# A change to a kernel

A Trainium2 kernel in raw Bass. Each change is traced through the code before it is run; then its result is given, and at the end why.

## The inputs

From the reference program:

~~~python
D_MODEL = 2048
BATCH = 1
SEQ = 512
DEPTH = 1
MIX_WIDTH = D_MODEL
ATTN_WIDTH = MIX_WIDTH // 2
LRU_WIDTH = MIX_WIDTH - ATTN_WIDTH
HEAD_DIM = 128
N_ATTN_HEADS = ATTN_WIDTH // HEAD_DIM
N_LRU_BLOCKS = 8
LRU_BLOCK = LRU_WIDTH // N_LRU_BLOCKS
CONV_WIDTH = 4
LRU_C = 8.0
Q_BLOCK = 128
D_FF = -(-8 * D_MODEL // (3 * 256)) * 256
IN_WIDTH = 3 * ATTN_WIDTH + 2 * LRU_WIDTH
RMS_EPS = 1e-6
kernel_name = "hymba_stickbreak_rglru_swiglu_sandwich"
_drawn_inputs = setup_inputs
def setup_inputs(seed: int = 0) -> dict:
    key = jax.random.key(seed)
    ks = jax.random.split(key, 20)
    f32 = jnp.float32
    def normal(k, shape, fan_in):
        return jax.random.normal(k, shape, f32) * (fan_in ** -0.5)
    def gain(k, shape):
        return 1.0 + 0.02 * jax.random.normal(k, shape, f32)
    def small(k, shape):
        return 0.01 * jax.random.normal(k, shape, f32)
    x = jax.random.normal(ks[0], (BATCH, SEQ, D_MODEL), f32)
    u = jax.random.uniform(ks[10], (DEPTH, LRU_WIDTH), f32, 0.9, 0.999)
    a0 = u ** (1.0 / LRU_C)
    lru_lambda = jnp.log(a0) - jnp.log1p(-a0)
    return {
        "x": x,
        "pre_mix_norm": gain(ks[1], (DEPTH, D_MODEL)),
        "post_mix_norm": gain(ks[2], (DEPTH, D_MODEL)),
        "pre_ffn_norm": gain(ks[3], (DEPTH, D_MODEL)),
        "post_ffn_norm": gain(ks[4], (DEPTH, D_MODEL)),
        "w_in": normal(ks[5], (DEPTH, D_MODEL, IN_WIDTH), D_MODEL),
        "conv_w": normal(ks[6], (DEPTH, CONV_WIDTH, LRU_WIDTH), CONV_WIDTH),
        "conv_b": small(ks[7], (DEPTH, LRU_WIDTH)),
        "w_rgate": normal(ks[8], (DEPTH, N_LRU_BLOCKS, LRU_BLOCK, LRU_BLOCK), LRU_BLOCK),
        "b_rgate": small(ks[9], (DEPTH, LRU_WIDTH)),
        "w_igate": normal(ks[11], (DEPTH, N_LRU_BLOCKS, LRU_BLOCK, LRU_BLOCK), LRU_BLOCK),
        "b_igate": small(ks[12], (DEPTH, LRU_WIDTH)),
        "lru_lambda": lru_lambda,
        "attn_out_norm": gain(ks[13], (DEPTH, ATTN_WIDTH)),
        "lru_out_norm": gain(ks[14], (DEPTH, LRU_WIDTH)),
        "w_out": normal(ks[15], (DEPTH, MIX_WIDTH, D_MODEL), MIX_WIDTH),
        "w_ffn_gate": normal(ks[16], (DEPTH, D_MODEL, D_FF), D_MODEL),
        "w_ffn_up": normal(ks[17], (DEPTH, D_MODEL, D_FF), D_MODEL),
        "w_ffn_down": normal(ks[18], (DEPTH, D_FF, D_MODEL), D_FF),
    }
def setup_inputs(seed=0):
    import zlib
    import numpy as np
    out = dict(_drawn_inputs(seed))
    spreads = {}
    factors = {'post_mix_norm': 3.351,
     'pre_ffn_norm': 3.552,
     'post_ffn_norm': 17.421,
     'b_rgate': 26.828,
     'b_igate': 8.0,
     'attn_out_norm': 15.42,
     'lru_out_norm': 16.86}
    for name, (base, spread) in spreads.items():
        noise = np.random.default_rng([zlib.crc32(name.encode()), seed]).standard_normal(out[name].shape)
        drawn = base * np.exp(spread * noise) if base else spread * noise
        out[name] = __import__('jax').numpy.asarray(drawn.astype(out[name].dtype))
    for name, factor in factors.items():
        out[name] = (out[name] * factor).astype(out[name].dtype)
    return out
~~~

## The kernel

This version passes the check below. Parts that the changes do not touch are left out, as marked.

~~~python
from contextlib import ExitStack
import concourse.bass as bass
from concourse import mybir
F32 = mybir.dt.float32
F32R = mybir.dt.float32r
ALU = mybir.AluOpType
ACT = mybir.ActivationFunctionType
AX_X = mybir.AxisListType.X
P = 128
HEADS = 8
PARAMS = 8
EPS = 1e-6
# ... lines 13 to 15 left out
class Steps:
    def __init__(self, engine, semaphore):
        self.engine, self.semaphore = engine, semaphore
        self.before, self.here = 0, 0
    def __call__(self, instruction):
        self.here += 1
        instruction.then_inc(self.semaphore, 1)
        self.engine.wait_ge(self.semaphore, self.before + self.here)
    def loop(self, index, first, per_pass):
        self.start = self.before + self.here
        self.before, self.here = index * per_pass + (self.start - first * per_pass), 0
    def end(self, passes, per_pass):
        assert self.here == per_pass, (self.here, per_pass)
        self.before, self.here = self.start + passes * per_pass, 0
def decoder_layer(nc, x, col_gains, g_post_mix, g_post_ffn, w_in, lru_params, w_rgate,
                  w_igate, w_out, w_gate, w_up, w_down, out):
    SEQ, D = x.shape
    TB = SEQ // P
    KT = D // P
    W = D // HEADS // 2
    HALF = D // 2
    NC = 512
    NN = D // NC
    KC = NC // P
    CH = KC * NC
    GROUPS = w_gate.shape[1] // NC
    SCALE = float(W) ** -0.5
    assert W == P and CH == KT * P and SEQ == 512 and KT == 16
    C_OUT = 5 * HEADS
    C_FFN = C_OUT + NN * (KT // KC)
    C_LAST = C_FFN + 12 * GROUPS
# ... lines 47 to 49 left out
    with ctx:
        def sb(name, shape, dt=F32, stack=ctx):
            return stack.enter_context(nc.sbuf_tensor(name, shape, dt))
        def sem(name):
            return ctx.enter_context(nc.semaphore(name))
        bank = [ctx.enter_context(nc.psum_tensor(f"bank{i}", [P, 512], F32)) for i in range(3)]
        scores3 = ctx.enter_context(nc.psum_tensor("scores3", [P, 3, 512], F32))
        bank += [scores3[:, i, :] for i in range(3)]
        bank += [ctx.enter_context(nc.psum_tensor(f"bank{i}", [P, 512], F32)) for i in (6, 7)]
        bank = [b[:, :] for b in bank]
        z_all = scores3[:, :, :].rearrange("p a b -> p (a b)")
        SET_A = [bank[i] for i in (0, 1, 2, 7)]
        SET_B = [bank[i] for i in (3, 4, 5, 6)]
        BABA, ABAB = [SET_B, SET_A] * 2, [SET_A, SET_B] * 2
# ... lines 64 to 70 stand in the diff
        act_hi = sb("act_hi", [P, KT, SEQ], F32R)
        act_lo = sb("act_lo", [P, KT, SEQ], F32R)
        ident = sb("ident", [P, P])
        ones = sb("ones", [P, P])
        gains = sb("gains", [P, 3, KT])
        in_gain, y_gain, ffn_gain = (gains[:, n, :] for n in range(3))
        stat = sb("stat", [P, 64])
        sums = stat[:, 0:4 * TB].rearrange("p (t n) -> p t n", n=4)
        total, mean_sq, root, rstd = (stat[:, 16 + 4 * n:20 + 4 * n] for n in range(4))
        half_mean, half_root, half_rstd = ([stat[:, 32 + 8 * n + 4 * w:36 + 8 * n + 4 * w] for w in range(2)]
                                           for n in range(3))
        with ExitStack() as head:
            x_in = sb("x_in", [P, TB, D], stack=head)
            square0 = sb("square0", [P, 2, NC], stack=head)
            diag0 = sb("diag0", [P, TB, P], stack=head)
        with ExitStack() as mix:
            sb("over_x_in", [P, TB, D], stack=mix)
            sb("over_square0", [P, 2, NC], stack=mix)
            sb("over_diag0", [P, TB, P], stack=mix)
            row_scale = sb("row_scale", [P, SEQ], stack=mix)
        with ExitStack() as mix:
            y_raw = sb("y_raw", [P, KT, SEQ], stack=mix)
# ... lines 93 to 95 left out
            prm_all = sb("prm_all", [P, HEADS, PARAMS + 2], stack=mix)
# ... lines 97 to 121 left out
            gelu_t = sb("gelu_t", [P, SEQ], stack=mix)
            ya_t = sb("ya_t", [P, SEQ], stack=mix)
        with ExitStack() as tail:
            mixed = sb("mixed", [P, TB, D], stack=tail)
            resid = sb("resid", [P, TB, D], stack=tail)
            square = sb("square", [P, NC], stack=tail)
            row_scale2 = sb("row_scale2", [P, SEQ], stack=tail)
            with ExitStack() as mid:
                gain1 = sb("gain1", [P, D], stack=mid)
                diag2 = sb("diag2", [P, TB, P], stack=mid)
            with ExitStack() as ffn:
                h_hi = sb("h_hi", [P, KC, SEQ], F32R, stack=ffn)
                h_lo = sb("h_lo", [P, KC, SEQ], F32R, stack=ffn)
                h_raw = sb("h_raw", [P, KC, SEQ], stack=ffn)
            with ExitStack() as end:
# ... lines 137 to 142 stand in the diff
        chunk_used = sem("chunk_used")
        x_loaded = [sem(f"x_loaded{n}") for n in range(4)]
        gains_loaded = sem("gains_loaded")
        consts_ready = sem("consts_ready")
        coef_ready = sem("coef_ready")
        squared = sem("squared")
        mean_ready = sem("mean_ready")
        root_ready = sem("root_ready")
        rstd_ready = sem("rstd_ready")
        turned = sem("turned")
        turned_hi = sem("turned_hi")
        turned_lo = sem("turned_lo")
        diag_ready = sem("diag_ready")
        row_sums = sem("row_sums")
# ... lines 157 to 179 left out
        ya_stored = sem("ya_stored")
# ... lines 181 to 191 left out
        yl_ready = sem("yl_ready")
        yl_stored = sem("yl_stored")
        y_hi = sem("y_hi")
# ... lines 195 to 198 left out
        mixed_squared = sem("mixed_squared")
        mixed_scaled = sem("mixed_scaled")
        last_out = sem("last_out")
        resid_loaded = sem("resid_loaded")
        gain1_loaded = sem("gain1_loaded")
# ... lines 204 to 211 left out
        down_out = sem("down_out")
        gain3_loaded = sem("gain3_loaded")
        part_scaled = sem("part_scaled")
        block_scaled = sem("block_scaled")
        last_scaled = sem("last_scaled")
        stored = sem("stored")
        act_steps = sem("act_steps")
        dve_steps = sem("dve_steps")
        pool_steps = sem("pool_steps")
        final_ready = [sem(f"final_ready{n}") for n in range(4)]
        block = ctx.enter_context(nc.Block())
        def rows(w, r0, c0):
            return w[bass.ds(r0, NC), bass.ds(c0, NC)].rearrange("(k p) n -> p k n", p=P)
        def lead(c0):
            return w_in[:, bass.ds(c0, P)].rearrange("(k p) n -> p k n", p=P)
        @block.sync
        def _(sp):
            def load(half, off, src, k):
                if not (isinstance(half, int) and 2 * half + off < 2):
                    sp.wait_ge(split_ready, 2 * half + off - 1)
                dst = w_raw[:, off % 2, :].rearrange("p (k n) -> p k n", k=k)
                sp.dma_start(dst, src).then_inc(raw_loaded[off % 2], 16)
            def load_gates(h, slot):
                for n, w in enumerate((w_rgate, w_igate)):
                    sp.dma_start(gate_w[:, slot, n, :], w[bass.ds(h, 1)].rearrange("a c d -> (a c) d"))\
                        .then_inc(gate_w_loaded[slot], 16)
            x_rows = x.rearrange("(t p) d -> p t d", p=P)
# ... lines 239 to 247 stand in the diff
            def head_pair(half, h0, last):
                for u in range(2):
                    h = h0 + u
                    for j in range(5):
                        off = 5 * u + 2 + j
                        if j < 3:
                            load(half, off, lead(h * P + (j + 2) * HALF), KT)
                        elif not (last and u == 1):
                            load(half, off, lead((h + 1) * P + (j - 3) * HALF), KT)
                        else:
                            load(half, off, rows(w_out, FIRST_KC[j - 3] * NC, 0), KC)
                        if j == 2 and not (isinstance(h, int) and h in (0, HEADS - 1)):
# ... lines 260 to 262 left out
            with sp.Fori(1, HEADS // 2 - 1) as t:
                head_pair(5 * t, 2 * t, False)
            head_pair(5 * (HEADS // 2 - 1), HEADS - 2, True)
            for c in range(C_OUT + 2, C_FFN):
                n, kc = divmod(c - C_OUT, KC)
                load(c // 2, c % 2, rows(w_out, (FIRST_KC[kc] if n == 0 else kc) * NC, n * NC), KC)
                if c >= C_OUT + 6 and c < C_OUT + 10:
                    q = c - C_OUT - 6
                    if q == 0:
                        sp.wait_ge(rstd_ready, 2)
                        sp.dma_start(gain1[:, :], g_post_mix.partition_broadcast(P)).then_inc(gain1_loaded, 16)
                    sp.dma_start(resid[:, q, :], x_rows[:, q, :]).then_inc(resid_loaded, 16)
# ... lines 275 to 288 left out
            sp.wait_ge(h_lo_ready, KC * GROUPS)
            sp.dma_start(gain3[:, :], g_post_ffn.partition_broadcast(P)).then_inc(gain3_loaded, 16)
            for tb in range(TB):
                sp.wait_ge(final_ready[tb], 1)
                sp.dma_start(out[tb * P:(tb + 1) * P, :], mixed[:, tb, :]).then_inc(stored, 16)
            sp.wait_ge(stored, 16 * TB)
        @block.tensor
        def _(pe):
# ... lines 297 to 301 left out
            def column_tile(half, off, ps, first=False):
                pe.wait_ge(split_ready, 2 * half + off + 1)
                for kt in range(KT):
                    if first:
                        pe.wait_ge(turned_lo, max(kt, 8) + 1)
# ... lines 307 to 316 left out
            for kt in range(KT):
                if kt % 4 == 0:
                    pe.wait_ge(x_loaded[kt // 4], 16)
                if kt >= 8:
                    pe.wait_ge(turned_lo, kt - 7)
# ... lines 322 to 424 left out
            def row_blocks(half, off, lhs, k0, banks, start, stop, free=None, inputs=None, sem_each=None):
                pe.wait_ge(split_ready, 2 * half + off + 1)
                for tb in range(TB):
# ... lines 428 to 437 left out
                    if sem_each is not None:
                        mm.then_inc(sem_each, 1)
                if sem_each is None:
                    mm.then_inc(chunk_used, 1)
            def token_sums(which, bnk):
                pe.wait_ge((ya_stored, yl_stored)[which], HEADS)
# ... lines 444 to 447 left out
            def free_first(tb, c):
                if c == 0:
                    if tb == 1:
                        pe.wait_ge(ri_ready, 2 * HEADS)
                    if tb == 2:
                        pe.wait_ge(g_out, HEADS)
                elif c == 1:
                    if tb == 3:
                        pe.wait_ge(ya_ready, HEADS)
                        token_sums(0, bank[6])
                        pe.wait_ge(mean_ready, 2)
                elif c == KC:
                    pe.wait_ge(mix_a, tb + 1)
                    if tb == 3:
                        token_sums(1, bank[7])
                        pe.wait_ge(mean_ready, 3)
# ... lines 464 to 479 left out
            def into_ffn(half, off, banks, kcs, early=False):
                for kc in kcs:
                    pe.wait_ge(split_ready, 2 * half + off + kc + 1)
                    slot = (off + kc) % 2
                    for f in range(KC):
                        for k in range(KC):
                            at = k * NC + f * P
                            mm = products(banks[f], (w_hi[:, slot, at:at + P], w_lo[:, slot, at:at + P]),
                                          (act_hi[:, KC * kc + k, :], act_lo[:, KC * kc + k, :]),
# ... lines 489 to 492 left out
            def turn_quarter(q):
                for k in range(4):
                    kt = 4 * q + k
                    pe.wait_ge(resid_ready, TB * (q + 1))
                    if q >= 1:
                        pe.wait_ge(turned_lo, KT + kt - 3)
                    turn(resid, kt, SET_B[k])
            F = C_FFN // 2
            pe.wait_ge(mix_b, TB * NN)
            turn_quarter(0)
            turn_quarter(1)
            for kc in range(KC):
                pe.wait_ge(turned_lo, KT + 4 * kc + 4)
                if kc == 0:
                    pe.wait_ge(mix_a, TB * NN)
                into_ffn(F, 0, SET_A, [kc])
                if kc < 2:
                    turn_quarter(kc + 2)
                if kc == 2:
                    across(1, diag2, SET_B[0])
            pe.wait_ge(row_scale_ready, 1)
            into_ffn(F, 4, SET_B, range(KC), True)
            def down(half, off, i, sets, free, is_last=False):
                for n in range(NN):
                    free(n)
                    row_blocks(half, off + n, (h_hi, h_lo), 0, sets[n], True, True,
                               inputs=(lambda k: pe.wait_ge(h_lo_ready, KC * i + k + 1)) if n == 0 else None,
                               sem_each=last_out if is_last and n == NN - 1 else None)
            def group(half, i, first=False):
                if first:
                    pe.wait_ge(gate_scaled, KC)
                else:
                    pe.wait_ge(down_out, TB * NN * (i - 1))
                into_ffn(half, 0, SET_A, range(KC))
                def free(n):
# ... lines 528 to 531 left out
                    if n >= 2:
                        pe.wait_ge(down_out, TB * NN * (i - 1) + TB * (n - 1))
                down(half, 4, i - 1, BABA, free)
                pe.wait_ge(down_out, TB * NN * (i - 1) + TB * 3)
                into_ffn(half, 8, SET_B, range(KC), True)
            group(F + 4, 1, True)
            with pe.Fori(2, GROUPS) as i:
                group(F - 2 + 6 * i, i)
            def free(n):
                if n == 0:
                    pe.wait_ge(down_out, TB * NN * (GROUPS - 1))
                if n == 1:
                    pe.wait_ge(h_made, KC * GROUPS)
                if n >= 2:
                    pe.wait_ge(down_out, TB * NN * (GROUPS - 1) + TB * (n - 1))
            down((C_LAST - 4) // 2, 0, GROUPS - 1, ABAB, free, True)
        def until_used(engine, half, off, after_w_out=False):
            if isinstance(half, int):
                c = 2 * half + off
                if c == C_FFN - 1:
                    engine.wait_ge(last_out, TB)
                else:
# ... lines 554 to 559 stand in the diff
            def high(half, off, kc=None, in_ffn=False):
                act.wait_ge(raw_loaded[off % 2], 16 * (half + off // 2 + 1))
                if not (isinstance(half, int) and 2 * half + off < 2):
                    until_used(act, half, off - 2, in_ffn)
                if kc is None:
                    nc.scalar.activation(w_hi[:, off % 2, :], w_raw[:, off % 2, :], ACT.Copy)\
                        .then_inc(hi_ready, 1)
                    return
                for k in range(KC):
                    cols, row = slice(k * NC, (k + 1) * NC), KC * kc + k
                    ins = nc.scalar.activation(w_hi[:, off % 2, cols], w_raw[:, off % 2, cols], ACT.Copy,
                                               scale=ffn_gain[:, row:row + 1])
                ins.then_inc(hi_ready, 1)
            def copy_high(dst, src, done, **scale):
                nc.scalar.activation(dst, src, ACT.Copy, **scale).then_inc(done, 1)
            def take_root(n):
# ... lines 576 to 585 stand in the diff
                    step(nc.scalar.activation(square0[:, 0, :], x_in[:, tb, q * NC:(q + 1) * NC], ACT.Square,
# ... lines 587 to 598 stand in the diff
            def q_high(h):
                if not (isinstance(h, int) and h == 0):
                    act.wait_ge(scores_ready, h)
                act.wait_ge(q_out, h + 1)
# ... lines 603 to 610 stand in the diff
                nc.scalar.activation(r_t[:, :], bank[banks[0]], ACT.Sigmoid, bias=prm[:, u, 5:6])\
                    .then_inc(ri_ready, 1)
                nc.scalar.activation(i_t[:, :], bank[banks[1]], ACT.Sigmoid, bias=prm[:, u, 6:7])\
                    .then_inc(ri_ready, 1)
            def decay(h, u):
                act.wait_ge(ri_ready, 2 * h + 2)
                nc.scalar.activation(u_t[:, :], r_t[:, :], ACT.Tanh, scale=prm[:, u, 8:9]).then_inc(ua_ready, 1)
                nc.scalar.activation(a_t[:, :], r_t[:, :], ACT.Exp, scale=prm[:, u, 9:10]).then_inc(ua_ready, 1)
                act.wait_ge(v2_ready, h + 1)
                nc.scalar.activation(d_t[:, :], d_t[:, :], ACT.Sqrt).then_inc(mult_ready, 1)
            PER_HEAD = 2
            def head_of(half, h0, u, last=False):
                h, off = h0 + u, 5 * u
                first = isinstance(h, int) and h == 0
                high(half, off + 3)
# ... lines 626 to 628 left out
                copy_high(k_hi[:, :], qk_t[:, :], k_hi_ready)
                high(half, off + 4)
# ... lines 631 to 635 left out
                nc.scalar.activation(soft[:, :], soft[:, :], ACT.Ln, bias=1.0).then_inc(smooth_ready, 1)
# ... lines 637 to 651 left out
                nc.scalar.activation(soft[:, 512:SC], z_all[:, 512:SC], ACT.Exp).then_inc(weight_ready, 1)
                act.wait_ge(logd_ready, h + 1)
                nc.scalar.activation(soft[:, 0:512], soft[:, 0:512], ACT.Exp).then_inc(weight_ready, 1)
# ... lines 655 to 657 left out
                nc.scalar.activation(gelu_t[:, :], gelu_t[:, :], ACT.Gelu_apprx_tanh).then_inc(gelu_ready, 1)
# ... lines 659 to 662 left out
                else:
                    for n in range(KC, 2 * KC):
                        y_high(n)
                    high(half, off + 7)
# ... lines 667 to 670 left out
            high(0, 2)
            head_of(0, 0, 0)
            head_of(0, 0, 1)
            with act.Fori(1, HEADS // 2 - 1) as t:
# ... lines 675 to 677 left out
            step.end(HEADS // 2 - 2, 2 * PER_HEAD)
            t = HEADS // 2 - 1
            head_of(5 * t, 2 * t, 0)
            head_of(5 * t, 2 * t, 1, True)
# ... lines 682 to 693 stand in the diff
            F = C_FFN // 2
            for c in range(C_OUT + 2, C_FFN):
                n, j = divmod(c - C_OUT, KC)
                high((c + 1) // 2, (c + 1) % 2, 0 if c + 1 == C_FFN else None)
                if j == (3 if n == 0 else 2):
                    until_used(act, (c - 1) // 2, (c - 1) % 2)
                    act.wait_ge(rstd_ready, 1)
                    act.wait_ge(y_lo, KT)
                    for tb in range(TB):
                        nc.scalar.activation(mixed[:, tb, n * NC:(n + 1) * NC], SET_A[tb], ACT.Copy,
                                             scale=half_rstd[0][:, tb:tb + 1]).then_inc(mix_a, 1)
                if n == 1 and j == 0:
                    half_roots(1)
# ... lines 707 to 716 stand in the diff
                    copy_high(act_hi[:, kt, :], SET_B[kt % 4], turned_hi)
            turned_high(0)
# ... lines 719 to 732 stand in the diff
                    nc.scalar.activation(h_raw[:, f, :], h_raw[:, f, :], ACT.Silu).then_inc(silu_ready, 1)
            def h_high(i):
                for f in range(KC):
                    act.wait_ge(h_made, KC * i + f + 1)
                    copy_high(h_hi[:, f, :], h_raw[:, f, :], h_hi_ready)
            high(F, 4, 0)
            high(F, 5, 1)
            silu(0)
            high(F, 6, 2)
            high(F, 7, 3)
            high(F, 8, 0)
            h_high(0)
            def group(half, i, last=False):
                for c in range(12):
                    nxt = c + 1
                    kc = nxt % 4 if nxt < 4 or nxt >= 8 else None
                    if nxt == 12:
                        kc = None if last else 0
                    high(half, nxt, kc, True)
# ... lines 752 to 754 left out
            with act.Fori(1, GROUPS - 1) as i:
                group(F - 2 + 6 * i, i)
            half = F - 2 + 6 * (GROUPS - 1)
            group(half, GROUPS - 1, True)
            before = TB * NN * (GROUPS - 1)
            for n in range(NN):
# ... lines 761 to 777 stand in the diff
            SUB = ALU.subtract
            def low(half, off, kc=None):
                dve.wait_ge(hi_ready, 2 * half + off + 1)
                s = off % 2
                if kc is None:
                    nc.vector.tensor_tensor(w_lo[:, s, :], w_raw[:, s, :], w_hi[:, s, :].bitcast(F32), SUB)\
                        .then_inc(split_ready, 1)
                    return
                for k in range(KC):
                    cols, row = slice(k * NC, (k + 1) * NC), KC * kc + k
                    ins = nc.vector.scalar_tensor_tensor(
                        out=w_lo[:, s, cols], in0=w_raw[:, s, cols], scalar=ffn_gain[:, row:row + 1],
                        in1=w_hi[:, s, cols].bitcast(F32), op0=ALU.mult, op1=SUB)
                ins.then_inc(split_ready, 1)
            def rest(dst, src, high_part, done):
                nc.vector.tensor_tensor(dst, src, high_part.bitcast(F32), SUB).then_inc(done, 1)
            def mean(dst, src, n):
                nc.vector.tensor_scalar(dst, src, 1.0 / n, EPS, ALU.mult, ALU.add).then_inc(mean_ready, 1)
            def diagonal(diag, n):
                dve.wait_ge(root_ready, n)
                step(nc.vector.reciprocal(rstd, root))
                for tb in range(TB):
                    ins = nc.vector.tensor_scalar(diag[:, tb, :], ident[:, :], rstd[:, tb:tb + 1], None,
                                                  ALU.mult)
                ins.then_inc(diag_ready, 1)
            dve.wait_ge(consts_ready, 1)
            dve.wait_ge(gains_loaded, 32)
            for kt in range(KT):
                dve.wait_ge(turned_hi, kt + 1)
                nc.vector.scalar_tensor_tensor(out=act_lo[:, kt, :], in0=bank[kt % 8],
# ... lines 808 to 814 stand in the diff
                    part = x_in[:, tb, q * NC:(q + 1) * NC]
# ... lines 816 to 825 stand in the diff
                nc.vector.tensor_tensor(dst, bnk, row_scale[:, :], ALU.mult).then_inc(done, 1)
            def q_scaled(half, off):
                until_used(dve, half, off)
                nc.vector.scalar_tensor_tensor(out=qk_t[:, :], in0=bank[0], scalar=SCALE,
                                               in1=row_scale[:, :], op0=ALU.mult, op1=ALU.mult)\
                    .then_inc(q_out, 1)
            def q_low(h):
                dve.wait_ge(q_hi_ready, h + 1)
                rest(q_lo[:, :], qk_t[:, :], q_hi[:, :], q_ready)
# ... lines 835 to 841 stand in the diff
            def half_mean_of(which, bnk):
                dve.wait_ge(ssq_ready, which + 1)
                mean(half_mean[which], bnk[:, 0:TB], HALF)
            def half_scale(which):
# ... lines 846 to 852 stand in the diff
            step(nc.vector.tensor_scalar(pos, pos, LRU_C, None, ALU.mult))
            nc.vector.tensor_scalar(neg, pos, -1.0, None, ALU.mult).then_inc(coef_ready, 1)
            step(nc.vector.memset(xs[:, 0:CONV - 1], 0.0))
            dve.wait_ge(consts_ready, 2)
            q_low(0)
            low(0, 2)
            PER_HEAD = 9
            def head_of(half, h0, u, last=False):
# ... lines 861 to 866 left out
                low(half, off + 3)
# ... lines 868 to 878 left out
                nc.vector.tensor_tensor(soft_d, soft_d, later[:, :].unsqueeze(1).broadcast_to([P, TB, P]),
                                        ALU.mult).then_inc(soft_ready, 1)
# ... lines 881 to 891 left out
                for k in range(1, CONV):
                    ins = nc.vector.scalar_tensor_tensor(out=xc[:, :], in0=xs[:, k:k + SEQ],
# ... lines 894 to 897 left out
                    else:
                        ins.then_inc(xc_ready, 1)
                until_used(dve, half, off + 4)
                if not first:
                    dve.wait_ge(yl_stored, h)
# ... lines 903 to 923 left out
                if not first:
                    dve.wait_ge(ya_stored, h)
# ... lines 926 to 931 left out
                step(nc.vector.tensor_scalar(d_t[:, :], u_t[:, :], 1.0, None, ALU.add))
                step(nc.vector.reciprocal(d_t[:, :], d_t[:, :]))
                nc.vector.scalar_tensor_tensor(out=d_t[:, :], in0=u_t[:, :], scalar=2.0, in1=d_t[:, :],
                                               op0=ALU.mult, op1=ALU.mult).then_inc(v2_ready, 1)
                step(nc.vector.tensor_tensor(i_t[:, :], i_t[:, :], xc[:, :], ALU.mult))
                dve.wait_ge(mult_ready, h + 1)
                step(nc.vector.tensor_tensor(i_t[:, :], i_t[:, :], d_t[:, :], ALU.mult))
                step(nc.vector.tensor_tensor_scan(u_t[:, :], a_t[:, :], i_t[:, :], 0.0, ALU.mult, ALU.add))
                dve.wait_ge(gelu_ready, h + 1)
                nc.vector.tensor_tensor(gelu_t[:, :], u_t[:, :], gelu_t[:, :], ALU.mult).then_inc(yl_ready, 1)
            head_of(0, 0, 0)
            head_of(0, 0, 1)
            with dve.Fori(1, HEADS // 2 - 1) as t:
                step.loop(t, 1, 2 * PER_HEAD)
                head_of(5 * t, 2 * t, 0)
                head_of(5 * t, 2 * t, 1)
            step.end(HEADS // 2 - 2, 2 * PER_HEAD)
# ... lines 949 to 954 stand in the diff
                nc.vector.scalar_tensor_tensor(out=mixed[:, tb, cols], in0=SET_B[tb],
                                               scalar=half_rstd[1][:, tb:tb + 1], in1=mixed[:, tb, cols],
                                               op0=ALU.mult, op1=ALU.add).then_inc(mix_b, 1)
# ... lines 958 to 960 left out
            F = C_FFN // 2
            for c in range(C_OUT + 2, C_FFN):
                n, j = divmod(c - C_OUT, KC)
                low((c + 1) // 2, (c + 1) % 2, 0 if c + 1 == C_FFN else None)
                if n == 1 and j == 0:
                    half_mean_of(1, bank[7])
                    half_scale(1)
                    dve.wait_ge(rstd_ready, 2)
                if n >= 1 and j == 0:
# ... lines 970 to 992 stand in the diff
                                                   op0=ALU.mult, op1=ALU.add).then_inc(resid_ready, 1)
            def turned_rest(q):
                for kt in range(4 * q, 4 * q + 4):
                    dve.wait_ge(turned_hi, KT + kt + 1)
                    rest(act_lo[:, kt, :], SET_B[kt % 4], act_hi[:, kt, :], turned_lo)
# ... lines 998 to 1000 left out
            low(F, 1, 1)
            add_mixed(2)
            turned_rest(1)
# ... lines 1004 to 1014 stand in the diff
                until_used(dve, half, off, True)
                for f in range(KC):
                    nc.vector.tensor_tensor(h_raw[:, f, :], SET_A[f], row_scale2[:, :], ALU.mult)\
                        .then_inc(gate_scaled, 1)
            def h_make(i, half, off):
                dve.wait_ge(silu_scaled, KC * (i + 1))
                for f in range(KC):
# ... lines 1022 to 1025 left out
                    nc.vector.tensor_tensor(h_raw[:, f, :], SET_B[f], h_raw[:, f, :], ALU.mult)\
# ... lines 1027 to 1029 left out
            def add_down(half, off, n, banks, first=False):
                until_used(dve, half, off, True)
                for tb in range(TB):
                    to = mixed[:, tb, n * NC:(n + 1) * NC]
                    if first:
                        nc.vector.tensor_copy(to, banks[tb]).then_inc(down_out, 1)
                    else:
                        nc.vector.tensor_tensor(to, banks[tb], to, ALU.add).then_inc(down_out, 1)
# ... lines 1038 to 1042 left out
            low(F, 7, 3)
            low(F, 8, 0)
            h_make(0, F, 7)
            def group(half, i, first=False, last=False):
                for c in range(12):
                    nxt = c + 1
                    kc = nxt % 4 if nxt < 4 or nxt >= 8 else None
                    if nxt == 12:
                        kc = None if last else 0
                    if c == 4:
                        gate_out(i, half, 3)
                    low(half, nxt, kc)
# ... lines 1055 to 1057 left out
            group(F + 4, 1, True)
            with dve.Fori(2, GROUPS - 1) as i:
                group(F - 2 + 6 * i, i)
            half = F - 2 + 6 * (GROUPS - 1)
            group(half, GROUPS - 1, False, True)
# ... lines 1063 to 1088 stand in the diff
            step(nc.gpsimd.memset(ident[:, :], 0.0))
            step(nc.gpsimd.memset(ones[:, :], 1.0))
# ... lines 1091 to 1104 left out
            pool.wait_ge(coef_ready, 4)
            def store(h, which, src, done):
                at = y_raw[:, bass.ds(h + HEADS * which, 1), :].rearrange("p a n -> p (a n)")
                step(nc.gpsimd.tensor_copy(at, src))
                step(nc.gpsimd.tensor_tensor(sq_t[:, :], src, src, ALU.mult))
                nc.gpsimd.tensor_tensor(ssq[:, which, :], ssq[:, which, :], sq_t[:, :], ALU.add)\
                    .then_inc(done, 1)
            def params(h, u):
                nc.gpsimd.tensor_copy(prm[:, u, :], prm_all[:, bass.ds(h, 1), :]
                                      .rearrange("p a n -> p (a n)")).then_inc(params_ready, 1)
            def head_of(h, u, more):
                pool.wait_ge(ya_ready, h + 1)
                store(h, 0, ya_t[:, :], ya_stored)
                pool.wait_ge(yl_ready, h + 1)
                store(h, 1, gelu_t[:, :], yl_stored)
# ... lines 1120 to 1123 left out
            with pool.Fori(0, HEADS // 2 - 1) as t:
                step.loop(t, 0, 8)
                head_of(2 * t, 0, True)
                head_of(2 * t + 1, 1, True)
# ... lines 1128 to 1142 stand in the diff
                    pool.wait_ge(silu_ready, KC * i + f + 1)
                    nc.gpsimd.tensor_tensor(h_raw[:, f, :], h_raw[:, f, :], row_scale2[:, :], ALU.mult)\
                        .then_inc(silu_scaled, 1)
# ... lines 1146 to 1156 stand in the diff
    import numpy as np
    import concourse.bacc as bacc
    from concourse.bass_utils import run_bass_kernel_spmd
# ... lines 1160 to 1164 left out
    arrays = {
# ... lines 1166 to 1170 left out
        "lru_params": params.reshape(PARAMS, HEADS, P).transpose(2, 1, 0),
# ... lines 1172 to 1186 left out
~~~

## The check

Each version is built for the chip and then run in the instruction-level simulator with its race detector on. The run must end, and the outputs must be finite and agree with the reference within bounds. A version can fail by a data race, a semaphore race, a deadlock, NaN or inf, wrong values, a read of memory that it has not written, or a refusal by the build. The simulator fills memory that was never written with NaN and refuses most reads of bytes that still belong to an earlier tile.

## Change 1, to the kernel above

~~~diff
--- before.py
+++ after.py
@@ -64,7 +64,6 @@
         FIRST_KC = (0, 2, 1, 3)
         Y_ORDER = [KC * kc + k for kc in FIRST_KC for k in range(KC)]
         GATE_BANKS, LAST_GATE_BANKS = (3, 4), (7, 1)
-        POOL_BLOCKS = (0, 2)
         w_raw = sb("w_raw", [P, 2, CH])
         w_hi = sb("w_hi", [P, 2, CH], F32R)
         w_lo = sb("w_lo", [P, 2, CH], F32R)
@@ -137,6 +136,7 @@
                 sb("over_h_hi", [P, KC, SEQ], F32R, stack=end)
                 sb("over_h_lo", [P, KC, SEQ], F32R, stack=end)
                 gain3 = sb("gain3", [P, D], stack=end)
+        last_cols = w_raw[:, 0, :].rearrange("p (t n) -> p t n", t=TB)
         raw_loaded = [sem(f"raw_loaded{n}") for n in range(2)]
         hi_ready = sem("hi_ready")
         split_ready = sem("split_ready")
@@ -239,9 +239,10 @@
             sp.dma_start(gains[:, :, :], col_gains).then_inc(gains_loaded, 16)
             sp.dma_start(prm_all[:, :, 0:PARAMS], lru_params).then_inc(gains_loaded, 16)
             for q in range(4):
+                if q == 3:
+                    load(0, 0, lead(0), KT)
                 cols = slice(q * NC, (q + 1) * NC)
                 sp.dma_start(x_in[:, :, cols], x_rows[:, :, cols]).then_inc(x_loaded[q], 16)
-            load(0, 0, lead(0), KT)
             load(0, 1, lead(HALF), KT)
             load_gates(0, 0)
             load_gates(1, 1)
@@ -554,6 +555,8 @@
                     engine.wait_ge(chunk_used, c + 1 - (c >= C_FFN))
             else:
                 engine.wait_ge(chunk_used, 2 * half + off + (0 if after_w_out else 1))
+        def y_source(ft):
+            return gelu_t[:, :] if ft == KT - 1 else y_raw[:, ft, :]
         @block.scalar
         def _(act):
             step = Steps(act, act_steps)
@@ -576,10 +579,16 @@
                 act.wait_ge(mean_ready, n)
                 nc.scalar.activation(root, mean_sq, ACT.Sqrt).then_inc(root_ready, 1)
             act.wait_ge(gains_loaded, 32)
+            lam = prm_all[:, :, PARAMS - 1]
+            pos, neg = prm_all[:, :, PARAMS], prm_all[:, :, PARAMS + 1]
+            step(nc.scalar.activation(pos, lam, ACT.Abs))
+            step(nc.scalar.activation(pos, pos, ACT.Exp, scale=-1.0))
+            step(nc.scalar.activation(pos, pos, ACT.Ln, bias=1.0))
+            nc.scalar.activation(neg, lam, ACT.Relu, scale=-1.0).then_inc(coef_ready, 1)
             for kt in range(KT):
                 act.wait_ge(turned, kt + 1)
                 copy_high(act_hi[:, kt, :], bank[kt % 8], turned_hi, scale=in_gain[:, kt:kt + 1])
-                if kt == 12:
+                if kt == 11:
                     high(0, 0)
             for q in range(4):
                 for tb in range(2):
@@ -587,12 +596,6 @@
                                               accum_out=sums[:, tb, q:q + 1]))
             high(0, 1)
             take_root(1)
-            lam = prm_all[:, :, PARAMS - 1]
-            pos, neg = prm_all[:, :, PARAMS], prm_all[:, :, PARAMS + 1]
-            step(nc.scalar.activation(pos, lam, ACT.Abs))
-            step(nc.scalar.activation(pos, pos, ACT.Exp, scale=-1.0))
-            step(nc.scalar.activation(pos, pos, ACT.Ln, bias=1.0))
-            nc.scalar.activation(neg, lam, ACT.Relu, scale=-1.0).then_inc(coef_ready, 1)
             act.wait_ge(consts_ready, 2)
             copy_high(tri_neg[:, :], made[:, 0, :], coef_ready)
             copy_high(ones_neg[:, :], made[:, 1, :], coef_ready)
@@ -603,8 +606,11 @@
                 copy_high(q_hi[:, :], qk_t[:, :], q_hi_ready)
             def y_high(n):
                 ft = Y_ORDER[n]
-                act.wait_ge(ya_stored if ft < HEADS else yl_stored, ft % HEADS + 1)
-                copy_high(act_hi[:, ft, :], y_raw[:, ft, :], y_hi, scale=y_gain[:, ft:ft + 1])
+                if ft == KT - 1:
+                    act.wait_ge(yl_ready, HEADS)
+                else:
+                    act.wait_ge(ya_stored if ft < HEADS else yl_stored, ft % HEADS + 1)
+                copy_high(act_hi[:, ft, :], y_source(ft), y_hi, scale=y_gain[:, ft:ft + 1])
             def gate_values(h, u, banks=GATE_BANKS):
                 act.wait_ge(gates_ready, h + 1)
                 act.wait_ge(params_ready, h + 1)
@@ -682,12 +688,18 @@
             def half_roots(which):
                 act.wait_ge(mean_ready, which + 2)
                 nc.scalar.activation(half_root[which], half_mean[which], ACT.Sqrt).then_inc(root_ready, 1)
-            def square_of(tb, n, made_before, before):
+            def square_of(tb, n, made_before, before, source=None):
                 act.wait_ge(*made_before)
                 if before + TB * n + tb > 0:
                     act.wait_ge(mixed_squared, before + TB * n + tb)
-                nc.scalar.activation(square[:, :], mixed[:, tb, n * NC:(n + 1) * NC], ACT.Square,
+                if source is None:
+                    source = mixed[:, tb, n * NC:(n + 1) * NC]
+                nc.scalar.activation(square[:, :], source, ACT.Square,
                                      accum_out=sums[:, tb, n:n + 1]).then_inc(mixed_squared, 1)
+            def root_of(tb, before):
+                act.wait_ge(mixed_squared, before + TB * (NN - 1) + tb + 1)
+                nc.scalar.activation(root[:, tb:tb + 1], sums[:, tb, NN - 1:NN], ACT.Sqrt, scale=1.0 / D,
+                                     bias=mean_sq[:, tb:tb + 1]).then_inc(root_ready, 1)
             half_roots(0)
             for n in range(3 * KC, 4 * KC):
                 y_high(n)
@@ -707,10 +719,11 @@
                 if n >= 1 and j == 1:
                     for tb in range(TB):
                         square_of(tb, n - 1, (mix_b, TB * (n - 1) + tb + 1), 0)
+            act.wait_ge(mean_ready, 4)
             for tb in range(TB):
                 square_of(tb, NN - 1, (mix_b, TB * (NN - 1) + tb + 1), 0)
+                root_of(tb, 0)
             high(F, 1, 1)
-            take_root(4)
             def turned_high(q):
                 for kt in range(4 * q, 4 * q + 4):
                     act.wait_ge(turned, KT + kt + 1)
@@ -719,14 +732,13 @@
             turned_high(1)
             turned_high(2)
             high(F, 2, 2)
-            turned_high(3)
             act.wait_ge(resid_ready, TB * 4)
             for tb in range(TB):
                 nc.scalar.activation(mixed[:, tb, :], resid[:, tb, :], ACT.Square,
                                      accum_out=total[:, tb:tb + 1]).then_inc(squared, 1)
-                if tb == 1:
-                    high(F, 3, 3)
             take_root(5)
+            turned_high(3)
+            high(F, 3, 3)
             def silu(i):
                 for f in range(KC):
                     act.wait_ge(gate_scaled, KC * i + f + 1)
@@ -761,17 +773,17 @@
                 if n < NN - 1:
                     high(half, 13 + n)
                 for tb in range(TB):
-                    square_of(tb, n, (down_out, before + TB * n + tb + 1), TB * NN)
+                    square_of(tb, n, (down_out, before + TB * n + tb + 1), TB * NN,
+                              last_cols[:, tb, :] if n == NN - 1 else None)
                     if n == NN - 1:
-                        act.wait_ge(mean_ready, 6 + tb)
-                        nc.scalar.activation(root[:, tb:tb + 1], mean_sq[:, tb:tb + 1], ACT.Sqrt)\
-                            .then_inc(root_ready, 1)
-                        if tb in POOL_BLOCKS:
-                            act.wait_ge(part_scaled, TB * (NN - 1))
-                            act.wait_ge(last_scaled, tb + 1)
-                            act.wait_ge(rstd_ready, 3 + tb)
-                            nc.scalar.activation(mixed[:, tb, :], mixed[:, tb, :], ACT.Copy,
-                                                 scale=rstd[:, tb:tb + 1]).then_inc(block_scaled, 1)
+                        act.wait_ge(mean_ready, 6)
+                        root_of(tb, TB * NN)
+                    if n == NN - 1 and tb == 1:
+                        act.wait_ge(part_scaled, TB * (NN - 1))
+                        act.wait_ge(last_scaled, 1)
+                        act.wait_ge(rstd_ready, 3)
+                        nc.scalar.activation(mixed[:, 0, :], mixed[:, 0, :], ACT.Copy,
+                                             scale=rstd[:, 0:1]).then_inc(block_scaled, 1)
         @block.vector
         def _(dve):
             step = Steps(dve, dve_steps)
@@ -808,7 +820,7 @@
                                                scalar=in_gain[:, kt:kt + 1],
                                                in1=act_hi[:, kt, :].bitcast(F32),
                                                op0=ALU.mult, op1=SUB).then_inc(turned_lo, 1)
-                if kt == 13:
+                if kt == 11:
                     low(0, 0)
             for q in range(4):
                 for tb in range(2, TB):
@@ -816,10 +828,11 @@
                     step(nc.vector.tensor_tensor_reduce(out=square0[:, 1, :], in0=part, in1=part, scale=1.0,
                                                         scalar=0.0, op0=ALU.mult, op1=ALU.add,
                                                         accum_out=sums[:, tb, q:q + 1]))
-            dve.wait_ge(act_steps, 8)
+            dve.wait_ge(act_steps, 11)
             step(nc.vector.reduce_sum(total, sums, AX_X))
             mean(mean_sq, total, D)
             diagonal(diag0, 1)
+            low(0, 1)
             dve.wait_ge(row_sums, 1)
             step(nc.vector.tensor_copy(row_scale[:, :], bank[7]))
             def scaled_out(dst, bnk, done):
@@ -835,7 +848,7 @@
             def y_low(n):
                 ft = Y_ORDER[n]
                 dve.wait_ge(y_hi, n + 1)
-                nc.vector.scalar_tensor_tensor(out=act_lo[:, ft, :], in0=y_raw[:, ft, :],
+                nc.vector.scalar_tensor_tensor(out=act_lo[:, ft, :], in0=y_source(ft),
                                                scalar=y_gain[:, ft:ft + 1],
                                                in1=act_hi[:, ft, :].bitcast(F32),
                                                op0=ALU.mult, op1=SUB).then_inc(y_lo, 1)
@@ -846,7 +859,6 @@
                 dve.wait_ge(root_ready, which + 2)
                 nc.vector.reciprocal(half_rstd[which], half_root[which]).then_inc(rstd_ready, 1)
             q_scaled(0, 0)
-            low(0, 1)
             pos, neg = prm_all[:, :, PARAMS], prm_all[:, :, PARAMS + 1]
             dve.wait_ge(coef_ready, 1)
             step(nc.vector.tensor_tensor(pos, pos, neg, ALU.add))
@@ -949,6 +961,10 @@
             t = HEADS // 2 - 1
             head_of(5 * t, 2 * t, 0)
             head_of(5 * t, 2 * t, 1, True)
+            def mean_but_last(count):
+                dve.wait_ge(mixed_squared, count)
+                step(nc.vector.reduce_sum(total, sums[:, :, 0:NN - 1], AX_X))
+                mean(mean_sq, total, D)
             def add_lru(n, tb):
                 cols = slice(n * NC, (n + 1) * NC)
                 dve.wait_ge(mix_a, TB * n + tb + 1)
@@ -970,23 +986,17 @@
                     until_used(dve, (c - 1) // 2, (c - 1) % 2)
                     for tb in range(TB):
                         add_lru(n - 1, tb)
-            dve.wait_ge(gain1_loaded, 16)
+                if c == C_FFN - 2:
+                    mean_but_last(TB * (NN - 1))
             for tb in range(TB):
                 dve.wait_ge(last_out, tb + 1)
                 add_lru(NN - 1, tb)
-            dve.wait_ge(mixed_squared, TB * NN)
-            step(nc.vector.reduce_sum(total, sums, AX_X))
-            mean(mean_sq, total, D)
-            last = slice((NN - 1) * NC, NN * NC)
-            for tb in range(TB):
-                ins = nc.vector.tensor_tensor(mixed[:, tb, last], mixed[:, tb, last], gain1[:, last], ALU.mult)
-            step(ins)
-            dve.wait_ge(root_ready, 4)
+            dve.wait_ge(root_ready, 7)
             step(nc.vector.reciprocal(rstd, root))
             dve.wait_ge(resid_loaded, 16 * TB)
-            dve.wait_ge(mixed_scaled, TB * (NN - 1))
             def add_mixed(q):
                 cols = slice(q * NC, (q + 1) * NC)
+                dve.wait_ge(mixed_scaled, TB * (q + 1))
                 for tb in range(TB):
                     nc.vector.scalar_tensor_tensor(out=resid[:, tb, cols], in0=mixed[:, tb, cols],
                                                    scalar=rstd[:, tb:tb + 1], in1=resid[:, tb, cols],
@@ -1004,11 +1014,11 @@
             add_mixed(3)
             turned_rest(2)
             low(F, 2, 2)
+            dve.wait_ge(squared, TB)
+            mean(mean_sq, total, D)
+            diagonal(diag2, 8)
             turned_rest(3)
             low(F, 3, 3)
-            dve.wait_ge(squared, TB)
-            mean(mean_sq, total, D)
-            diagonal(diag2, 5)
             dve.wait_ge(row_sums, 2)
             nc.vector.tensor_copy(row_scale2[:, :], SET_B[0]).then_inc(row_scale_ready, 1)
             def gate_out(i, half, off):
@@ -1063,26 +1073,32 @@
             for n in range(NN - 1):
                 low(half, 13 + n)
                 add_down(half, 12 + n, n, ABAB[n])
-            dve.wait_ge(gain3_loaded, 16)
-            for tb in range(TB):
-                one = slice(tb, tb + 1)
+            def last_sum(tb):
                 dve.wait_ge(last_out, TB + tb + 1)
-                nc.vector.tensor_tensor(mixed[:, tb, last], ABAB[NN - 1][tb], mixed[:, tb, last], ALU.add)\
-                    .then_inc(down_out, 1)
-                dve.wait_ge(mixed_squared, 2 * TB * NN - TB + tb + 1)
-                step(nc.vector.reduce_sum(total[:, one], sums[:, tb, :], AX_X))
-                mean(mean_sq[:, one], total[:, one], D)
-                nc.vector.tensor_tensor(mixed[:, tb, last], mixed[:, tb, last], gain3[:, last], ALU.mult)\
-                    .then_inc(last_scaled, 1)
-                dve.wait_ge(root_ready, 6 + tb)
-                nc.vector.reciprocal(rstd[:, one], root[:, one]).then_inc(rstd_ready, 1)
-                if tb not in POOL_BLOCKS:
-                    dve.wait_ge(rstd_ready, 3 + tb)
-                    dve.wait_ge(last_scaled, tb + 1)
-                    dve.wait_ge(part_scaled, TB * (NN - 1))
-                    nc.vector.scalar_tensor_tensor(out=mixed[:, tb, :], in0=mixed[:, tb, :],
-                                                   scalar=rstd[:, one], in1=resid[:, tb, :],
-                                                   op0=ALU.mult, op1=ALU.add).then_inc(final_ready[tb], 1)
+                nc.vector.tensor_tensor(last_cols[:, tb, :], ABAB[NN - 1][tb],
+                                        mixed[:, tb, (NN - 1) * NC:NN * NC], ALU.add).then_inc(down_out, 1)
+            def last_rstd(tb):
+                dve.wait_ge(root_ready, 9 + tb)
+                nc.vector.reciprocal(rstd[:, tb:tb + 1], root[:, tb:tb + 1]).then_inc(rstd_ready, 1)
+            def add_resid(tb):
+                dve.wait_ge(rstd_ready, 3 + tb)
+                dve.wait_ge(part_scaled, TB * (NN - 1))
+                dve.wait_ge(last_scaled, tb + 1)
+                nc.vector.scalar_tensor_tensor(out=mixed[:, tb, :], in0=mixed[:, tb, :],
+                                               scalar=rstd[:, tb:tb + 1], in1=resid[:, tb, :],
+                                               op0=ALU.mult, op1=ALU.add).then_inc(final_ready[tb], 1)
+            last_sum(0)
+            mean_but_last(2 * TB * NN - TB)
+            last_rstd(0)
+            last_sum(1)
+            last_rstd(1)
+            last_sum(2)
+            add_resid(1)
+            last_sum(3)
+            last_rstd(2)
+            add_resid(2)
+            last_rstd(3)
+            add_resid(3)
         @block.gpsimd
         def _(pool):
             step = Steps(pool, pool_steps)
@@ -1128,15 +1144,15 @@
             step.end(HEADS // 2 - 1, 8)
             head_of(HEADS - 2, 0, False)
             head_of(HEADS - 1, 1, False)
-            def scale_parts(gain, before, done):
-                for n in range(NN - 1):
+            def scale_parts(gain, before, parts, done):
+                for n in range(parts):
                     for tb in range(TB):
                         cols = slice(n * NC, (n + 1) * NC)
                         pool.wait_ge(mixed_squared, before + TB * n + tb + 1)
                         nc.gpsimd.tensor_tensor(mixed[:, tb, cols], mixed[:, tb, cols], gain[:, cols],
                                                 ALU.mult).then_inc(done, 1)
             pool.wait_ge(gain1_loaded, 16)
-            scale_parts(gain1, 0, mixed_scaled)
+            scale_parts(gain1, 0, NN, mixed_scaled)
             pool.wait_ge(row_scale_ready, 1)
             def scale_silu(i):
                 for f in range(KC):
@@ -1146,11 +1162,15 @@
             with pool.Fori(0, GROUPS) as i:
                 scale_silu(i)
             pool.wait_ge(gain3_loaded, 16)
-            scale_parts(gain3, TB * NN, part_scaled)
-            for m, tb in enumerate(POOL_BLOCKS):
-                pool.wait_ge(block_scaled, m + 1)
-                nc.gpsimd.tensor_tensor(mixed[:, tb, :], mixed[:, tb, :], resid[:, tb, :], ALU.add)\
-                    .then_inc(final_ready[tb], 1)
+            scale_parts(gain3, TB * NN, NN - 1, part_scaled)
+            for tb in range(TB):
+                pool.wait_ge(down_out, TB * NN * GROUPS - TB + tb + 1)
+                nc.gpsimd.tensor_tensor(mixed[:, tb, (NN - 1) * NC:NN * NC], last_cols[:, tb, :],
+                                        gain3[:, (NN - 1) * NC:NN * NC], ALU.mult).then_inc(last_scaled, 1)
+                if tb == 1:
+                    pool.wait_ge(block_scaled, 1)
+                    nc.gpsimd.tensor_tensor(mixed[:, 0, :], mixed[:, 0, :], resid[:, 0, :], ALU.add)\
+                        .then_inc(final_ready[0], 1)
 def kernel(x, pre_mix_norm, post_mix_norm, pre_ffn_norm, post_ffn_norm, w_in, conv_w, conv_b,
            w_rgate, b_rgate, w_igate, b_igate, lru_lambda, attn_out_norm, lru_out_norm, w_out,
            w_ffn_gate, w_ffn_up, w_ffn_down):
~~~

### Trace

**Step 1. Hunks in order.**
- `POOL_BLOCKS` is removed. `last_cols` is a view of `w_raw[:, 0, :]`.
- SP: `load(0, 0)` moves before the x load for q=3.
- `y_source`: ft 15 is read from `gelu_t`.
- ACT: the lambda chain moves first, and `high(0, 0)` moves to kt 11. `y_high` waits `yl_ready` for ft 15. `square_of` gains a source. `root_of` is new.
- ACT, FFN entry: `take_root(5)` now precedes `turned_high(3)`.
- ACT tail: block 0 only is scaled, after tb 1.
- DVE: `low(0, 0)` and `low(0, 1)` are earlier, and the `act_steps` wait is 11. `mean_but_last` is new. `add_mixed` waits per quarter. `diagonal(diag2, 8)` moves before `turned_rest(3)`. The tail is rewritten.
- Pool: scales four parts of gain1 and three of gain3, then the last columns, and adds resid for block 0.

**Step 2. Start-up.** `load(0, 0)` has no `split_ready` wait, so SP cannot stall there. ACT's three `step` calls now precede eight squares (4 q × 2 tb), so 3 + 8 = 11 matches `dve.wait_ge(act_steps, 11)`. `prm_all` is covered by `act.wait_ge(gains_loaded, 32)`. The lambda Relu still makes the first `coef_ready` increment. At kt 11, ACT's `high(0, 0)` needs only the DMA, and DVE's `low(0, 0)` needs `hi_ready` 1. `low(0, 1)` follows `diagonal`, which waits `root_ready` 1, and ACT runs `high(0, 1)` before that root. There is no cycle.

**Step 3. Is `gelu_t` still intact when ft 15 is read?** Head 7's last write gives `yl_ready` = 8, which ACT waits for. DVE's `y_low` waits `y_hi`. Pool only reads `gelu_t` in `store(7, 1)`, beside ACT's read.

Does dropping the `yl_stored` wait expose Pool's copy into `y_raw[:, 15]`? `y_raw` and `mixed` are each 8192 fp32 per partition, and the stacks put them over one another. Row 15 is then `mixed[:, 3, 1536:2048]`, written at n=3. The n=0 writes touch rows 0, 4, 8 and 12. Before n=1, `half_roots(1)` waits `mean_ready` 3. That follows `token_sums(1)`, which waits `yl_stored` 8. The resid and gain1 loads wait `rstd_ready` 2, behind the same chain. The n=3 write is therefore ordered.

**Step 4. Counts.** `mean_ready`: 1, halves 2 and 3, `mean_but_last` 4, `squared` 5, last 6. `root_ready`: 1, halves 2 and 3, `root_of` 4 to 7, `take_root(5)` gives 8, tail 9 to 12. The waits 7, 8 and `9 + tb` agree. `rstd_ready`: 1, 2, then 3 to 6, and they agree too.

**Step 5. `mean_but_last`, first use.** It runs at c = C_OUT+14 and waits `mixed_squared` 12. ACT makes the n=2 squares at c = C_OUT+13, from `mix_b` produced at DVE's c = C_OUT+12. That progresses. `mean_sq` = sum of three parts / D + EPS, and `root_of` adds the fourth part times 1/D with bias `mean_sq[:, tb:tb+1]`. The value is right. `sums[:, tb, 3]` is written after `mean_ready` 4. At the second use ACT may write `sums[:, 0, 3]` during the reduce, but the reduce reads columns 0 to 2 only, so the bytes are disjoint.

**Step 6. `add_mixed`.** Pool waits `gain1_loaded` and each square before scaling; `mixed_scaled` reaches 16. DVE waits 4, 8, 12, 16 for q = 0 to 3. The removed `gain1_loaded` wait belonged to DVE's own gain1 multiply, which is gone too.

**Step 7. FFN entry on ACT and DVE.** ACT: `high(F, 2, 2)`, wait `resid_ready` 16, squares, `take_root(5)`, `turned_high(3)`. DVE: `add_mixed(3)`, `turned_rest(2)`, `low(F, 2, 2)`, wait `squared`, mean, `diagonal(diag2, 8)`, `turned_rest(3)`. `resid_ready` 16 comes before DVE waits `squared`, so there is no cycle. `rstd` is rewritten only after `resid_ready` 16 was seen through ACT.

**Step 8. What does PE do with SET_B meanwhile?** After kc=1 it runs `turn_quarter(3)`: kt 12 goes to `SET_B[0]`, which is bank 3, then 13, 14, 15 to the others. At kc=2 it waits `turned_lo` KT+12 = 28, which covers kt up to 11. It then runs `into_ffn(F, 0, SET_A, [2])`, then `across(1, diag2, SET_B[0])`, which writes bank 3 again. The readers of kt 12 in bank 3 are `copy_high(act_hi[:, kt, :], SET_B[kt % 4], turned_hi)` and `rest(act_lo[:, kt, :], SET_B[kt % 4], ...)`. The second gives `turned_lo` 29.

Does anything make `across` wait for 29? Before the change, `diag_ready` came from a diagonal issued after `turned_rest(3)` on the in-order Vector queue, so waiting for diag2 covered those reads. Now the diagonal is issued first. ACT also issues `turned_high(3)` only after `take_root(5)`, so `diag_ready` can rise before either read of bank 3. PE's wait for `turned_lo` 32 stands at kc=3, after `across`. `split_ready` for chunk F+2 comes from `low(F, 2, 2)`, also before those reads.

The body of `across` is left out, so a wait inside it is not visible. On the printed lines, nothing orders its write after the reads.

**Step 9. Consequence.** The Trainium skill's PSUM page says a TensorE write and a ScalarE or VectorE read on one bank and quadrant at once raise a collision, and asks for a semaphore guard by bank. The kc=2 matmuls may delay `across` in practice, which could keep values right, but duration is no ordering and a race detector would not accept it.

**Step 10. `last_cols`.** CH = 2048, so the view is [P, 4, 512]. The last chunks are offsets 12 to 15. Offset 14 is the last in slot 0, and its ACT and DVE reads precede PE's use of it. `last_sum(0)` waits `last_out` 5, from chunk 15's products, so slot 0 is free. The operands, one in PSUM and one in SBUF, are legal.

**Step 11. Tail order.** ACT does tb 0 and tb 1, then waits `last_scaled` 1, `part_scaled` 12 and `rstd_ready` 3. DVE's `last_rstd(0)` needs `root_ready` 9, already given. `add_resid(1)` needs `last_scaled` 2, which Pool gives before waiting `block_scaled`. Pool waits `down_out` total − 4 + tb + 1, matching `last_sum(tb)`. Pool overwrites `mixed` last columns only after that sum has read them, and touches no PSUM. Each block gets one `final_ready`. This completes.

**Step 12. Weighing.** Counts, values and the tail hold. The one open fault is the reuse of bank 3 by `across` while kt 12 awaits its two readers; moving the diagonal removed the ordering that the printed code had. The forecast is a data race on that bank, with doubt left only for a wait inside the unprinted `across`.

Verdict before the run: it fails with a data race (chance of passing: 30 in 100).

### Result

The version failed with a data race.

~~~text
PsumBankConflict: PSUM bank conflict (core 0): PE WRITE(scores3) and the earlier Activation READ(scores3) both use PSUM bank 3, partitions 0-31, and nothing orders them: the earlier instruction is Activation instruction #299 and engine PE is only synchronized with Activation instructions through #298.
Prior Instruction I-6024 : ACT Activation wait:S[turned]>=29 out=[dt.float32r@act_hi_set+6144:[[8192, 128], [1, 512]]] in=[dt.float32@scores3_set:[[1536, 128], [1, 512]], 0, 1, 0] func=ActivationFunctionType.Copy  update:S[turned_hi]++1
Current Instruction I-3650 :  PE Matmult wait:S[diag_ready]>=2 out=[dt.float32@scores3_set:[[1536, 128], [1, 512]]] in=[dt.float32@diag2_set:[[512, 128], [1, 512]], dt.float32@ones_set:[[128, 128], [1, 128]]] start_tensor_calc=True stop_tensor_calc=True tile_size=(128, 128) tile_position=(0, 0)  update:S[row_sums]++1
~~~

## Trying a fix

Step 8 found it. The message's PE write into `scores3`, bank 3, under `diag_ready` 2 is `across(1, diag2, SET_B[0])`; Activation #299, waiting for `turned` 29, is the kt 12 copy. PE must wait for `turned_lo` 29, which covers both readers.

~~~diff
--- before.py
+++ after.py
@@ -511,4 +511,5 @@
                     turn_quarter(kc + 2)
                 if kc == 2:
+                    pe.wait_ge(turned_lo, KT + 13)
                     across(1, diag2, SET_B[0])
             pe.wait_ge(row_scale_ready, 1)
~~~

The Vector read behind `turned_lo` 29 itself waits for `turned_hi` 29, so both bank 3 reads precede the write. The new wait closes no cycle: `turn_quarter(3)` is issued before it, and neither `take_root(5)`, `turned_high(3)` nor `turned_rest(3)` needs `row_sums` 2. The other three banks are next written after `turned_lo` 32. The remaining risk is a second fault in left-out lines or in the rewritten tail. Chance of passing: 88 in 100.

The patched version passed the check.

The run confirms that the message's pair is now ordered and that the program ends with values in bounds; the patched version was not run on a chip. The patch cures the fault: `KT + 13` is the smallest `turned_lo` count that covers kt 12. The early `diagonal` stays, and the wait holds `across` back only for reads that must come before its write. A wait for `turned_lo` 29 ahead of the diagonal on DVE would deadlock, because `turned_rest(3)`, which gives that count, now stands behind the diagonal on the same queue. Moving the diagonal back behind `turned_rest(3)` would undo part of the reordering.

## Why change 1 failed

The deciding rule comes from the Trainium skill's PSUM page: accesses by different engines to one bank and quadrant must be kept apart by a semaphore. Of the producer's own queue, the wait on `diag_ready` covers only what was issued before the increment, together with what that work had waited for.

In the passing kernel the diagonal came after `turned_rest(3)`, whose reads wait for `turned_hi`, so the wait on `diag_ready` covered both readers of bank 3. A chip would be exposed too: overlap raises a collision with wrong reads, and an early `across` overwrites kt 12.

The trace in hindsight. Step 8 decided it, and its count of 28 for the last `turned_lo` wait before `across` holds. Its open point was the unprinted body of `across`: the run shows that no wait there orders the write after the ACT read. The patched version passes with one wait added, so no second fault was hidden behind this one in the simulator. That agrees with steps 2, 3, 10 and 11, which close the start-up, `gelu_t` and the tail.

To carry over. When a change moves a producer ahead of other accesses on its own queue, check every engine that waits on that producer's semaphore: the wait may also have ordered the reuse of memory, such as a PSUM bank, that those accesses still need.
